# A change to a kernel

A Trainium2 kernel in raw Bass. Each change is traced through the code before it is run; then its result is given, and at the end why.

## The inputs

From the reference program:

~~~python
D_MODEL = 1024
BATCH = 1
SEQ = 256
DEPTH = 2
N_MIXERS = 2
N_ATTN_LAYERS = (DEPTH + 1) // 2
N_HGRN_LAYERS = DEPTH // 2
DILATED_GROUPS = ((128, 1), (512, 4), (2048, 16))
N_GROUPS = len(DILATED_GROUPS)
ATTN_HEADS = 8
ATTN_HEAD_DIM = D_MODEL // ATTN_HEADS
ATTN_WIDTH = ATTN_HEADS * ATTN_HEAD_DIM
NUM_BUCKETS = 32
MAX_DISTANCE = 2048
HGRN_HEADS = 8
HGRN_KDIM = 128
HGRN_VDIM = D_MODEL // HGRN_HEADS
HGRN_FWD = HGRN_HEADS * HGRN_KDIM
HGRN_CHUNK = 64
FFN_HIDDEN = ((8 * D_MODEL // 3 + 255) // 256) * 256
RMS_EPS = 1e-6
kernel_name = "hybrid_dilated_attn_hgrn2_swiglu_adaln"
_drawn_inputs = setup_inputs
def setup_inputs(seed: int = 0) -> dict:
    key = jax.random.key(seed)
    ks = jax.random.split(key, 20)
    f32 = jnp.float32
    def nrm(k, shape, fan_in, mult=1.0):
        return jax.random.normal(k, shape, f32) * (mult * fan_in ** -0.5)
    def gain(k, shape):
        return 1.0 + 0.05 * jax.random.normal(k, shape, f32)
    return {
        "x": jax.random.normal(ks[0], (BATCH, SEQ, D_MODEL), f32),
        "c": jax.random.normal(ks[1], (BATCH, D_MODEL), f32),
        "rel_bias": 0.5 * jax.random.normal(ks[2], (NUM_BUCKETS, N_GROUPS * ATTN_HEADS), f32),
        "ada_w": nrm(ks[3], (DEPTH, D_MODEL, 6 * D_MODEL), D_MODEL, 0.5),
        "ada_b": 0.02 * jax.random.normal(ks[4], (DEPTH, 6 * D_MODEL), f32),
        "norm_mix": gain(ks[5], (DEPTH, D_MODEL)),
        "norm_ffn": gain(ks[6], (DEPTH, D_MODEL)),
        "attn_w_qkv": nrm(ks[7], (N_ATTN_LAYERS, D_MODEL, N_GROUPS * 3 * ATTN_WIDTH), D_MODEL),
        "attn_w_out": nrm(ks[8], (N_ATTN_LAYERS, ATTN_WIDTH, D_MODEL), ATTN_WIDTH),
        "attn_q_gain": gain(ks[9], (N_ATTN_LAYERS, N_GROUPS, ATTN_HEAD_DIM)),
        "attn_k_gain": gain(ks[10], (N_ATTN_LAYERS, N_GROUPS, ATTN_HEAD_DIM)),
        "hgrn_w_in": nrm(ks[11], (N_HGRN_LAYERS, D_MODEL, 2 * HGRN_FWD + 2 * D_MODEL), D_MODEL),
        "hgrn_w_out": nrm(ks[12], (N_HGRN_LAYERS, D_MODEL, D_MODEL), D_MODEL),
        "hgrn_gnorm": gain(ks[13], (N_HGRN_LAYERS, HGRN_VDIM)),
        "hgrn_lower_bounds": jax.random.normal(ks[14], (DEPTH, HGRN_FWD), f32),
        "ffn_w1": nrm(ks[15], (DEPTH, D_MODEL, FFN_HIDDEN), D_MODEL),
        "ffn_w3": nrm(ks[16], (DEPTH, D_MODEL, FFN_HIDDEN), D_MODEL),
        "ffn_w2": nrm(ks[17], (DEPTH, FFN_HIDDEN, D_MODEL), FFN_HIDDEN),
    }
def setup_inputs(seed=0):
    import zlib
    import numpy as np
    out = dict(_drawn_inputs(seed))
    spreads = {}
    factors = {'norm_mix': 4.039,
     'attn_q_gain': 8.0,
     'attn_k_gain': 8.0,
     'hgrn_gnorm': 5.375,
     'hgrn_lower_bounds': 3.429,
     'norm_ffn': 3.932}
    for name, (base, spread) in spreads.items():
        noise = np.random.default_rng([zlib.crc32(name.encode()), seed]).standard_normal(out[name].shape)
        drawn = base * np.exp(spread * noise) if base else spread * noise
        out[name] = __import__('jax').numpy.asarray(drawn.astype(out[name].dtype))
    for name, factor in factors.items():
        out[name] = (out[name] * factor).astype(out[name].dtype)
    return out
~~~

## The kernel

This version passes the check below. Parts that the changes do not touch are left out, as marked.

~~~python
from contextlib import ExitStack
import numpy as np
import concourse.bass as bass
from concourse import mybir
ALU = mybir.AluOpType
ACT = mybir.ActivationFunctionType
AX_X = mybir.AxisListType.X
F32 = mybir.dt.float32
F32R = mybir.dt.float32r
I32 = mybir.dt.int32
P = 128
SEQ = 256
D = 1024
KC = D // P
T = SEQ // P
HEADS = 8
GROUPS = ((128, 1), (512, 4), (2048, 16))
NG = len(GROUPS)
BUCKETS = 32
MAX_DISTANCE = 2048
F = ((8 * D // 3 + 255) // 256) * 256
FC = 256
NF = F // FC
EPS = 1e-6
MASKED = -1e30
UNIT = 2048
RAW = 6
# ... lines 28 to 34 left out
ADA_RING = 2
ADA_BLOCKS = 6 * D // ADA_COLS
ORDER0 = (0, 2, 4, 1, 3, 5, 6, 7, 8)
ADA_FFN0 = 8 * KC
# ... lines 39 to 42 left out
M_FFN0 = M_OUT0 + 4
M_IN = M_FFN0 + 3 * NF
M_OUT1 = M_IN + 16
M_FFN1 = M_OUT1 + 4
# ... lines 47 to 74 left out
def hybrid_trunk(nc, a, out):
    TABLE = 2 * P + P - 1
    GH = NG * HEADS
    with ExitStack() as ctx:
# ... lines 79 to 82 left out
        bank = [ctx.enter_context(nc.psum_tensor(f"bank{i}", [P, 512], F32)) for i in range(8)]
        ring_at = -(-nc.sbuf_base // 32) * 32
        ring = sb("ring", [P, RAW * UNIT])
        raw = nc.alloc_sbuf_tensor_at("raw", [P, RAW, UNIT], F32, offset=ring_at)
        wlo = nc.alloc_sbuf_tensor_at("wlo", [P, RAW, UNIT], F32R, offset=ring_at)
# ... lines 88 to 91 left out
        hT_hi = sb("hT_hi", [P, KC, SEQ], F32R)
        hT_lo = sb("hT_lo", [P, KC, SEQ], F32R)
        oT_hi = sb("oT_hi", [P, KC, SEQ], F32R)
        oT_lo = sb("oT_lo", [P, KC, SEQ], F32R)
# ... lines 96 to 99 left out
        cols = sb("cols", [P, 80])
        cact = sb("cact", [P, KC])
        mod_a = sb("mod_a", [P, 2, 2, KC])
        mod_b = sb("mod_b", [P, 2, 2, KC])
        lb = sb("lb", [P, 2, KC])
        lbd = sb("lbd", [P, KC])
        small = sb("small", [P, 64])
        eps = sb("eps", [P, 1])
# ... lines 108 to 111 left out
        def part(at, shape):
            v = arena[:, at:at + int(np.prod(shape))]
            if len(shape) > 1:
                names = "abcd"[:len(shape)]
                v = v.rearrange(f"p ({' '.join(names)}) -> p {' '.join(names)}",
                                **{k: n for k, n in zip(names, shape)})
            return v
        hT = part(0, [KC, SEQ])
        xn = part(3072, [T, D])
# ... lines 121 to 127 left out
        bias = part(12800, [2, NG, SEQ])
# ... lines 129 to 139 left out
        gates = xn
        nat = part(5120, [T, 512])
        rE = part(6144, [2, 1024])
        rZ = part(8192, [2, 1024])
        rV = part(10240, [T, 1024])
        Am = part(12288, [3, 512])
        sq = sb("sq", [P, T, 512])
        diagonal = sb("diagonal", [P, P], I32)
        levels = part(13824, [(LEVELS - 1) * P // 2]).bitcast(I32)
# ... lines 149 to 154 stand in the diff
            c = (48 if kc >= 4 else 56) + kc % 4
            return small[:, c:c + 1]
        def hidT(v, n):
            return v[:, 2 * (n % 4):2 * (n % 4) + 2, :]
        scratch = nc.dram_tensor("bias_rows", (GH, TABLE), F32, kind="Internal").ap()
        raw_in = [sem(f"raw_in{i}") for i in range(RAW)]
        ada_in = [sem(f"ada_in{i}") for i in range(ADA_RING)]
# ... lines 162 to 174 stand in the diff
            yres_t y_first y_half newton
            r_nat r_tr r_tev r_fg r_k r_ln r_lk r_S r_G r_D r_E r_q r_mm r_A r_zero r_X r_o r_oev r_osq r_ored r_oln r_orstd
            r_on r_otr r_ohi r_olo""".split()
        s = {n: sem(n) for n in names}
        block = ctx.enter_context(nc.Block())
        def cols_of(w, c0, n, k0, nk):
            return w.rearrange("(k p) n -> p k n", p=P)[:, k0:k0 + nk, c0:c0 + n]
        def pieces(m):
            if m < M_OUT0:
                pr, j = divmod(m, QU)
# ... lines 185 to 189 left out
                k0 = 4 * (j % 2)
# ... lines 191 to 199 left out
            layer, r = (0, m - M_FFN0) if m < M_IN else (1, m - M_FFN1)
# ... lines 201 to 233 left out
        def _(sp):
# ... lines 235 to 266 left out
            for m in range(3, UNITS):
                if m == M_FFN0 + 8:
                    sp.wait_ge(s["att_nm"], 2 * HEADS)
                    sp.dma_start(levels, a["pair_masks"][:, P:]).then_inc(s["masks_in"], 16)
                load_unit(m)
                if m == RAW - 1:
                    sp.wait_ge(s["tab_cp"], 1)
                    sp.dma_start(scratch, tabT).then_inc(s["tab_out"], 16)
                if m in (RAW + 2, RAW + 3):
                    sp.wait_ge(s["tab_out"], 16)
                    sp.wait_ge(s["first_sum"], 2 * KC - 1)
                    load_bias(sp, m - RAW - 2)
                if m == 20:
                    sp.dma_start(diagonal[:], a["pair_masks"][:, 0:P]).then_inc(s["masks_in"], 16)
# ... lines 281 to 292 stand in the diff
            pool.memset(ones[:], 1.0).then_inc(s["pool_setup"], 1)
            pool.memset(eps[:], EPS).then_inc(s["pool_setup"], 1)
            pool.memset(rel3, 0.0).then_inc(s["pool_setup"], 1)
            pool.wait_ge(s["pool_setup"], 1)
            pool.affine_select(out=ident[:], in_=ident[:], compare_op=ALU.not_equal, fill=1.0, base=0,
                               pattern=[[-1, P]], channel_multiplier=1).then_inc(s["pool_setup"], 1)
            pool.memset(tiny[:], 1e-37).then_inc(s["pool_setup"], 1)
            for name, r0, nr in ROWS:
                src = a[name].rearrange(ROW_AP[name], d=P)
                pool.dma_start(rows[r0:r0 + nr, :], src).then_inc(s["rows_in"], 16)
            src = a["ada_b"][0:1, 0:2 * D].rearrange("a (k d) -> (a k) d", d=P)
            pool.dma_start(rows[BIAS0:BIAS0 + 2 * KC, :], src).then_inc(s["rows_in"], 16)
            pool.wait_ge(s["pool_setup"], 4)
# ... lines 306 to 310 left out
            def ada_load(n):
                layer, b, k = n // (ADA_BLOCKS * KC), n // KC % ADA_BLOCKS, n % KC
                if k == 0:
# ... lines 314 to 320 left out
                    pool.dma_start(acc[0:1, blk % 2, :], a["ada_b"][layer:layer + 1, b * ADA_COLS:(b + 1) * ADA_COLS]
                                   ).then_inc(s[f"adab_in{blk % 2}"], 16)
                if n == 2 * KC:
                    pool.wait_ge(s["first_sum"], 2 * KC - 1)
                if n >= 2 * KC + ADA_RING:
# ... lines 326 to 333 stand in the diff
                if LEVELS * half + level > 2:
                    pool.wait_ge(s["r_q"], LEVELS * half + level - 2)
                if level < LEVELS:
# ... lines 337 to 339 left out
                    pool.tensor_tensor(v(E)[:, :, 0, :], mid, v(Gk)[:, :, 0, :], ALU.subtract)
                    i = pool.tensor_tensor(v(E)[:, :, 1, :], v(G)[:, :, 1, :], mid, ALU.subtract)
                else:
                    v = lambda y: y.rearrange("p (h t n) -> p h t n", t=2, n=P)
                    end = v(G)[:, :, 0, P - 1:P].to_broadcast([P, 4, P])
                    pool.tensor_tensor(v(E)[:, :, 0, :], end, v(Gk)[:, :, 0, :], ALU.subtract)
                    i = pool.tensor_copy(v(E)[:, :, 1, :], v(G)[:, :, 1, :])
                i.then_inc(s["r_D"], 1)
# ... lines 348 to 353 stand in the diff
                ada_load(n)
        PURE = PAIRS * QU
        def chunk_end(n):
            if n < 3:
                return 4 + n
            pr, c = divmod(n, 5)
# ... lines 360 to 377 left out
        LATE = 4 * (PAIRS - 1)
# ... lines 379 to 382 left out
        def width(J):
            return 384 * (head_tile(J)[1] + 1)
        def probs(J):
            if J == LATE + 2:
                return part(6144, [768]), part(6912, [768])
            at = 384 if J == LATE + 1 else 0
# ... lines 389 to 398 left out
            return bank[b[J]][:, 384:512] if J in b else bank[7][:, 0:P]
        def mixed_bank(half, t):
            return bank[(4 if half else 6) + t]
# ... lines 402 to 414 stand in the diff
                for name, value in high:
                    pe.wait_ge(s[name], value)
# ... lines 417 to 423 stand in the diff
                            pe.wait_ge(s[name], value)
                    mm = product(lhs_lo, w[0], t, False, last)
                    if t == 0 and tile_done is not None:
                        mm.then_inc(s[tile_done], 1)
                if block_done is not None:
                    mm.then_inc(s[block_done], 1)
# ... lines 430 to 439 stand in the diff
                    mm.then_inc(s["xn_tr"], 1)
            def first_units(q, m, dst):
                for t in range(T):
                    for j in range(2):
                        n = 4 * q + 2 * t + j + 1
                        unit(m + j, hT_hi, hT_lo, 4, 4 * j, 512, dst, j == 0, j == 1, tiles=(t,),
                             high=[("xn_hi", n)], low=[("xn_lo", n)])
# ... lines 447 to 450 left out
                    if q == 2:
                        pe.wait_ge(s["yres_t"], 4 * (q - 1) + 3)
# ... lines 453 to 456 left out
            def reduce_task(r):
# ... lines 458 to 464 left out
                src = acc[:, blk % 2, :]
                if kind == "row":
                    mm = nc.tensor.matmul(bank[7][:], ones[:], src[:, half:half + 512], start=True, stop=True)
                else:
                    for j in range(kind):
                        mm = nc.tensor.matmul(bank[7][:, j:j + 1], src[:, j * P:(j + 1) * P], ones[:, 0:1],
                                              start=True, stop=True)
                mm.then_inc(s["ada_red"], 1)
            def first_reduce(half, dst):
                pe.wait_ge(s["first_sum"], KC * (half + 1) - 1)
                for j in range(KC):
                    mm = nc.tensor.matmul(dst[:, j:j + 1], acc[:, half, j * P:(j + 1) * P], ones[:, 0:1],
# ... lines 477 to 627 left out
            Y = [[bank[0], bank[1]], [bank[2], bank[3]]]
# ... lines 629 to 656 left out
            def ffn(f, base):
                q = 2 * f + 1
                first_units(q, base, [[bank[0]], [bank[1]]])
                for r in range(TRIPLE, 3 * NF - TRIPLE):
# ... lines 661 to 667 left out
                    if kind == 0 and j == NF - 1:
                        pe.wait_ge(s["f_lo"], NF * f + NF - 2)
# ... lines 670 to 672 left out
                    for t in range(T):
                        if t:
                            hidden_transposes(f, hidden_after(r))
                        if kind < 2:
                            unit(base + r, hT_hi, hT_lo, 4, 4 * kind, 512, [[gate_bank(j, 0)], [gate_bank(j, 1)]],
                                 kind == 0, kind == 1, tiles=(t,))
# ... lines 679 to 688 stand in the diff
                    if j == NF - TRIPLE:
                        hidden_transposes(f, NF - 1)
                if f == 0:
                    for j in last[:-1]:
                        last_unit(j, 1)
                    last_unit(NF - 1, 1, ks=(0,))
# ... lines 695 to 703 stand in the diff
                n = NF * f + jt
                pe.wait_ge(s["f_hid"], n + 1)
                if n:
                    pe.wait_ge(s["f_lo"], n)
                for k in range(2):
                    for t in range(T):
                        mm = nc.tensor.transpose(hidden_bank(jt)[:, k * SEQ + t * P:k * SEQ + (t + 1) * P],
                                                 hid[:, t, k * P:(k + 1) * P], ident[:])
                mm.then_inc(s["f_tr"], 1)
            ffn(0, M_FFN0)
            def rec_transposes(n):
# ... lines 715 to 718 left out
                for h in range(4):
                    for t in range(T):
                        mm = nc.tensor.transpose(bank[6 + h // 2][:, h % 2 * SEQ + t * P:h % 2 * SEQ + (t + 1) * P],
                                                 nat[:, t, h * P:(h + 1) * P], ident[:])
                mm.then_inc(s["r_tr"], 1)
            def rec_product(half, o):
                level = o - 1
                dst = bank[4 + o % 2]
# ... lines 727 to 737 left out
                for h in range(4):
                    if o < 2:
                        tok = slice(h * SEQ + o * P, h * SEQ + (o + 1) * P)
                        mm = nc.tensor.matmul(dst[:, h * P:(h + 1) * P], k_[:, tok], q_[:, tok], start=True, stop=True)
                        continue
                    if level == LEVELS:
                        mm = nc.tensor.matmul(dst[:, h * P:(h + 1) * P], k_[:, h * SEQ:h * SEQ + P],
                                              q_[:, h * SEQ + P:(h + 1) * SEQ], start=True, stop=True)
                        continue
                    for t in range(T):
# ... lines 748 to 750 left out
                        if n >= 32:
                            for first in range(0, P, 2 * n):
                                late = slice(tok.start + first + n, tok.start + first + 2 * n)
                                early = slice(tok.start + first, tok.start + first + n)
                                mm = nc.tensor.matmul(y[first:first + n, first // 2:first // 2 + n], k_[:, early],
# ... lines 756 to 759 left out
                        mm = nc.tensor.matmul(y, k_[:, tok], cols_t, start=True, stop=True)
# ... lines 761 to 820 left out
        def _(act):
            count = {}
            def copy(dst, src):
                return nc.scalar.activation(dst, src, ACT.Copy)
            def round_unit(m):
                if m >= UNITS:
                    return
                act.wait_ge(raw_in[m % RAW], need[m])
                if m >= SPL and m not in spare_hi:
                    act.wait_ge(s["pe_unit"], m - SPL + 1)
                copy(hi_of(m), raw[:, m % RAW, :]).then_inc(s["rounded"], 1)
            def ada_row(r):
                blk, _, half = TASKS[r]
# ... lines 834 to 868 stand in the diff
                act.wait_ge(s["h0_aff"], 2 * half + t + 1)
                copy(hT_hi[:, 4 * half:4 * half + 4, cut], hT[:, 4 * half:4 * half + 4, cut]).then_inc(s["xn_hi"], 1)
            act.wait_ge(s["c_t"], 1)
            nc.scalar.activation(cact[:], bank[0][:, 0:KC], ACT.Silu).then_inc(s["cact_s"], 1)
            nc.scalar.preload_act_table_set("natural_log_exp_and_others")
            for t in range(T):
                norm_stats(0, t)
                if t == 0:
                    act.wait_ge(s["newton"], 3)
                    nc.scalar.activation(xn[:, 0], x[:, 0], ACT.Copy, scale=small[:, 2:3]).then_inc(s["xn_s"], 1)
            act.wait_ge(s["newton"], 6)
            nc.scalar.activation(xn[:, 1], x[:, 1], ACT.Copy, scale=small[:, 3:4]).then_inc(s["xn_s"], 1)
            for t in range(T):
                for g in range(2):
                    act.wait_ge(s["xn_tr"], 2 * t + g + 1)
# ... lines 884 to 886 left out
            copy(tabT, bank[2][0:GH, 0:TABLE]).then_inc(s["tab_cp"], 1)
            act.wait_ge(s["half_in"], 32)
            copy(whi[:, 0, 0:UNIT // 2], raw[:, 0, 0:UNIT // 2]).then_inc(s["half_rounded"], 1)
# ... lines 890 to 911 left out
            def qk_evac(n, which):
# ... lines 913 to 917 left out
                dst, src = view((qT, kT)[which][:, pr % 2, g, :]), view(qk_bank(n, which)[:])
                if which == 0:
                    src = src[:, :, ::-1]
# ... lines 921 to 936 left out
            def att_evac(J):
                act.wait_ge(s["att_tr"], J + 1)
                if J:
                    act.wait_ge(s["att_pv"], before(J))
                if head_tile(J)[1]:
                    copy(probs(J)[1][:, 0:512], score_bank(J)[:])
                    i = copy(probs(J)[1][:, 512:768], wide_bank(J)[:, 0:256])
                else:
                    i = copy(probs(J)[1], score_bank(J)[:, 0:384])
                i.then_inc(s["pt_ev"], 1)
# ... lines 947 to 982 left out
            att_evac(LATE)
            att_evac(LATE + 1)
            att_evac(LATE + 2)
            att_out(LATE)
            att_out(LATE + 1)
            round_unit(M_FFN0)
# ... lines 989 to 996 stand in the diff
                nc.scalar.preload_act_table(ACT.Silu)
                norm_round(2 * f + 1, 1)
                for r in range(1, 3 * NF - 1):
                    kind, j = ffn_step(r)
                    round_unit(base + r + AHEAD)
                    if f == 0:
                        for task in tasks_at(M_FFN0 + r):
# ... lines 1004 to 1008 left out
                    if jt is not None:
                        n = NF * f + jt
                        act.wait_ge(s["f_tr"], n + 1)
                        if n >= 4:
                            act.wait_ge(s["pe_unit"], base_of(n - 4) + 1)
                        copy(hidT(oT_hi, n), hidden_bank(jt)[:].rearrange("p (k t) -> p k t", k=2)
                             ).then_inc(s["f_hi"], 1)
# ... lines 1016 to 1134 left out
        def _(dve):
            def fp(v):
                return v.bitcast(F32)
            def split_unit(m):
                if m >= UNITS:
                    return
                dve.wait_ge(s["rounded"], m + 1)
                nc.vector.tensor_tensor(wlo[:, m % RAW, :], raw[:, m % RAW, :], fp(hi_of(m)), ALU.subtract
                                        ).then_inc(s["split"], 1)
# ... lines 1144 to 1163 left out
            def first_modulation(half):
                dve.wait_ge(s["mod_red"], half + 1)
                at = 48 if half else 56
                src = bank[7][:, 0:KC]
                if half == 0:
                    src = small[:, 48:56]
# ... lines 1170 to 1178 left out
            def first_affine(half, t):
                cut = slice(t * P, (t + 1) * P)
# ... lines 1181 to 1187 left out
                nc.vector.tensor_tensor(v(hT_lo), v(hT), fp(v(hT_hi)), ALU.subtract).then_inc(s["xn_lo"], 1)
            def ada_evac(r):
                blk, kind, half = TASKS[r]
                layer = blk // ADA_BLOCKS
                dve.wait_ge(s["ada_red"], r + 1)
                src = bank[7][:, 0:KC]
# ... lines 1194 to 1206 left out
            done = [0]
            def refine(y, ss, n, c, inv):
                v, w = small[:, c:c + n], small[:, c + n:c + 2 * n]
                nc.vector.tensor_scalar(v, ss, -0.5 * inv, -0.5 * EPS, ALU.mult, ALU.add)
                nc.vector.tensor_tensor(w, y, y, ALU.mult).then_inc(s["newton"], 1)
                dve.wait_ge(s["newton"], done[0] + 1)
                nc.vector.tensor_tensor(w, w, v, ALU.mult).then_inc(s["newton"], 1)
                dve.wait_ge(s["newton"], done[0] + 2)
                nc.vector.scalar_tensor_tensor(out=y, in0=w, scalar=1.5, in1=y, op0=ALU.add, op1=ALU.mult
                                               ).then_inc(s["newton"], 1)
                dve.wait_ge(s["newton"], done[0] + 3)
                done[0] += 3
            def norm_refine(q, t):
# ... lines 1220 to 1236 stand in the diff
                    v = lambda y: y[:, 4 * g:4 * g + 4, t * P:(t + 1) * P]
                    nc.vector.tensor_tensor(v(hT_lo), v(hT), fp(v(hT_hi)), ALU.subtract).then_inc(s["xn_lo"], 1)
            def boundary(q, base, late_head=False):
                residual(q - 1, base - 1, range(2))
# ... lines 1241 to 1250 left out
            def residual(q, last_unit, blocks):
                g = gate[:, q % 2, :]
                for b in blocks:
                    t, c = divmod(b, 2)
                    if b == 0:
                        dve.wait_ge(s["y_first"], q + 1)
                    if b >= 2 and q == 3:
# ... lines 1258 to 1270 stand in the diff
            norm_refine(0, 0)
            first_sum(0, 2)
            norm_refine(0, 1)
            first_sum(0, 3)
            dve.wait_ge(s["cols_t"], 1)
            nc.vector.tensor_copy(cols[:, 0:NROWS], bank[1][:, 0:NROWS]).then_inc(s["cols_s"], 1)
            dve.wait_ge(s["cols_s"], 1)
            nc.vector.tensor_scalar(cols[:, GAIN0:GAIN0 + NG], cols[:, GAIN0:GAIN0 + NG], float(P) ** -0.5, None,
                                    ALU.mult).then_inc(s["cols_s"], 1)
# ... lines 1280 to 1355 left out
            def att_out(J):
                h, qt = head_tile(J)
                dve.wait_ge(s["ot_hi"], J + 1)
                cut = slice(qt * P, (qt + 1) * P)
# ... lines 1360 to 1381 left out
            split_unit(M_OUT0 + 2)
# ... lines 1383 to 1386 left out
            split_unit(M_OUT0 + 3)
            att_out(LATE)
            att_out(LATE + 1)
            split_unit(M_FFN0)
# ... lines 1391 to 1397 stand in the diff
                    kind, j = ffn_step(r)
                    split_unit(base + r + AHEAD)
                    jt = hidden_after(r)
                    if jt is not None:
                        n = NF * f + jt
                        dve.wait_ge(s["f_hi"], n + 1)
                        nc.vector.tensor_tensor(hidT(oT_lo, n), hidden_bank(jt)[:].rearrange("p (k t) -> p k t", k=2),
                                                fp(hidT(oT_hi, n)), ALU.subtract).then_inc(s["f_lo"], 1)
                    if kind == 1:
# ... lines 1407 to 1410 left out
                        for t in range(T):
                            i = nc.vector.tensor_tensor(hid[:, t], gate_bank(j, t)[:, FC:2 * FC], sil[:, t], ALU.mult)
                        i.then_inc(s["f_hid"], 1)
                    for n in range(*ada_in_ffn(f, r)):
                        ada_op(n)
                    if f == 0:
                        for task in tasks_at(M_FFN0 + r):
# ... lines 1418 to 1424 stand in the diff
                if half == 0:
                    dve.wait_ge(s["lb_s"], 1)
                    nc.vector.tensor_scalar(lb[:, 1, :], lb[:, 0, :], -1.0, 1.0, ALU.mult, ALU.add
# ... lines 1428 to 1431 left out
                for h in range(4):
                    c = 4 * half + h
                    cut = slice(h * SEQ, (h + 1) * SEQ)
# ... lines 1435 to 1438 left out
                nc.vector.tensor_scalar(rk[half], forget, -1.0, 1.0, ALU.mult, ALU.add).then_inc(s["r_k"], 1)
                dve.wait_ge(s["r_k"], half + 1)
                dve.wait_ge(s["r_ln"], half + 1)
                for h in range(4):
                    for t in range(T):
                        cut = slice(h * SEQ + t * P, h * SEQ + (t + 1) * P)
# ... lines 1445 to 1464 left out
            def rec_take(half, o):
# ... lines 1466 to 1470 left out
                if o < 2:
                    dst = Am[:, o].rearrange("p (h t) -> p h t", h=4)
                    v = lambda y: y
                else:
                    n = gh(o - 1)
                    dst = Am[:, 0:2].rearrange("p t (g b two h) -> p (t g) b two h", g=4, two=2, h=n)[:, :, :, 1, :]
                    v = lambda y: y.rearrange("p g (b h) -> p g b h", h=n)
                m, blocks = (diagonal[:], 4) if o < 2 else (levels[:, (o - 2) * 64:(o - 1) * 64], 8)
# ... lines 1479 to 1487 left out
            def rec_gate(half, t):
# ... lines 1489 to 1494 left out
                for h in range(4):
                    cut = slice((4 * half + h) * P, (4 * half + h + 1) * P)
# ... lines 1497 to 1500 left out
            def rec_out_rest(half, t):
                dve.wait_ge(s["r_ohi"], 2 * half + t + 1)
                cut = slice(t * P, (t + 1) * P)
# ... lines 1504 to 1533 left out
            split_unit(M_OUT1 + 2)
            for t in range(T):
                rec_squares(1, t)
            for t in range(T):
                rec_gate(1, t)
            split_unit(M_OUT1 + 3)
# ... lines 1540 to 1546 stand in the diff
        ("hgrn_lower_bounds", 46, 16), ("hgrn_gnorm", 62, 1)]
ROW_AP = {"norm_mix": "a (k d) -> (a k) d", "norm_ffn": "a (k d) -> (a k) d",
          "attn_q_gain": "a g d -> (a g) d", "attn_k_gain": "a g d -> (a g) d",
          "hgrn_lower_bounds": "a (k d) -> (a k) d", "hgrn_gnorm": "a d -> a d"}
# ... lines 1551 to 1595 left out
~~~

## The check

Each version is built for the chip and then run in the instruction-level simulator with its race detector on. The run must end, and the outputs must be finite and agree with the reference within bounds. A version can fail by a data race, a semaphore race, a deadlock, NaN or inf, wrong values, a read of memory that it has not written, or a refusal by the build. The simulator fills memory that was never written with NaN and refuses most reads of bytes that still belong to an earlier tile.

## Change 1, to the kernel above

~~~diff
--- before.py
+++ after.py
@@ -149,6 +149,9 @@
         spare_hi = {M_FFN0 + 1: nc.alloc_sbuf_tensor_at("spare0", [P, UNIT], F32R, offset=arena_at + 4 * 9216),
                     M_IN + 1: nc.alloc_sbuf_tensor_at("spare1", [P, UNIT], F32R, offset=arena_at + 4 * 7168),
                     M_FFN1 + 1: nc.alloc_sbuf_tensor_at("spare2", [P, UNIT], F32R, offset=arena_at + 4 * 6144)}
+        def split_of(m):
+            second = [n for n in sorted(spare_hi) if n <= m]
+            return ("split_second", len(second)) if m in spare_hi else ("split", m + 1 - len(second))
         def hi_of(m):
             return spare_hi[m][:, :] if m in spare_hi else whi[:, m % SPL, :]
         def first_shift(kc):
@@ -162,13 +165,13 @@
         first_in = [sem(f"first_in{i}") for i in range(2 * FIRST)]
         bias_in = [sem(f"bias_in{i}") for i in range(2)]
         names = """x_in c_in rows_in masks_in rel_in tab_out out_done half_in
-            rounded split pe_unit half_rounded
+            rounded split split_second pe_unit half_rounded
             pool_setup
             c_t cols_t cols_s cact_s lbd_s lb_s
             first_sum first_mm mod_red mod_sum mod_ev
             ada_used ada_red ada_ev adab_in0 adab_in1 ada_zero h0_raw h0_aff
             tab_mm tab_cp
-            xn_ssq xn_ln xn_rstd xn_s xn_tr xn_aff xn_aff_s xn_hi xn_lo res
+            xn_ssq xn_b xn_ln xn_rstd xn_s xn_tr xn_aff xn_aff_s xn_hi xn_lo res
             qk_sq qk_red qk_ln qk_rstd qk_norm qk_tr qk_tev v_ev
             att_s att_m att_nm att_p att_rs att_pn att_tr pt_ev att_pv ot_hi ot_ev
             f_sil f_hid f_tr f_hi f_lo
@@ -281,12 +284,11 @@
                 for h in range(2, HEADS):
                     if m == QU * (h // 2 + 1) + 4 * (h % 2):
                         load_bias(sp, h)
-            for b in range(2 * T):
-                t, c = divmod(b, 2)
+            blocks = [(0, 0, 512), (0, 512, 512), (1, 0, 512), (1, 512, 256), (1, 768, 256)]
+            for b, (t, c, n) in enumerate(blocks):
                 sp.wait_ge(s["res"], 4 * 3 + b + 1)
-                sp.dma_start(out[0, t * P:(t + 1) * P, c * 512:(c + 1) * 512], x[:, t, c * 512:(c + 1) * 512]
-                             ).then_inc(s["out_done"], 16)
-            sp.wait_ge(s["out_done"], 16 * 2 * T)
+                sp.dma_start(out[0, t * P:(t + 1) * P, c:c + n], x[:, t, c:c + n]).then_inc(s["out_done"], 16)
+            sp.wait_ge(s["out_done"], 16 * len(blocks))
         @block.gpsimd
         def _(pool):
             pool.memset(ident[:], 0.0).then_inc(s["pool_setup"], 1)
@@ -326,8 +328,15 @@
                     pool.wait_ge(s["ada_used"], n - 2 * KC - ADA_RING + 1)
                 pool.dma_start(ada_w[:, n % ADA_RING], a["ada_w"][layer, k * P:(k + 1) * P, b * ADA_COLS:(b + 1) * ADA_COLS]
                                ).then_inc(ada_in[n % ADA_RING], 16)
+            def split_second(m):
+                pool.wait_ge(s["rounded"], m + 1)
+                pool.tensor_tensor(wlo[:, m % RAW, :], raw[:, m % RAW, :], hi_of(m).bitcast(F32), ALU.subtract
+                                   ).then_inc(s["split_second"], 1)
             for n in range(2 * KC, ADA_FFN1):
+                if n == ADA_FFN0 + ADA_RING:
+                    split_second(M_FFN0 + 1)
                 ada_load(n)
+            split_second(M_IN + 1)
             def rec_diff(half, level):
                 E, G, Gk = rE[:, level % 2], rG[half], rGk[half]
                 pool.wait_ge(s["r_G"], half + 1)
@@ -348,6 +357,7 @@
             for half in range(2):
                 for level in range(1, LEVELS + 1):
                     rec_diff(half, level)
+            split_second(M_FFN1 + 1)
             pool.wait_ge(s["r_q"], 2 * LEVELS)
             pool.wait_ge(s["r_mm"], 2 * PRODUCTS)
             for n in range(ADA_FFN1, 2 * ADA_BLOCKS * KC):
@@ -402,13 +412,13 @@
         @block.tensor
         def _(pe):
             def unit(m, lhs_hi, lhs_lo, nk, k0, n, dst, first, last, tiles=range(T), tile_done=None, ks=None,
-                     cols=None, block_done=None, high=(), low=()):
+                     cols=None, at=0, block_done=None, high=(), low=()):
                 w = [v.rearrange("p (k n) -> p k n", k=nk) for v in (hi_of(m), wlo[:, m % RAW, :])]
                 def product(lhs, w, t, start, stop):
                     for k in ks or range(nk):
                         for c in cols or range(len(dst[t])):
-                            mm = nc.tensor.matmul(dst[t][c][:, 0:n], lhs[:, k0 + k, t * P:(t + 1) * P],
-                                                  w[:, k, c * 512:c * 512 + n],
+                            mm = nc.tensor.matmul(dst[t][c][:, at:at + n], lhs[:, k0 + k, t * P:(t + 1) * P],
+                                                  w[:, k, c * 512 + at:c * 512 + at + n],
                                                   start=start and k == 0, stop=stop and k == nk - 1)
                     return mm
                 pe.wait_ge(s["rounded"], m + 1)
@@ -417,7 +427,8 @@
                 for t in tiles:
                     product(lhs_hi, w[0], t, first, False)
                     if t == tiles[0]:
-                        pe.wait_ge(s["split"], m + 1)
+                        name, value = split_of(m)
+                        pe.wait_ge(s[name], value)
                     product(lhs_hi, w[1], t, False, False)
                     if t == tiles[0]:
                         for name, value in low:
@@ -430,10 +441,10 @@
                 if t == T - 1 and (ks is None or nk - 1 in ks) and cols is None:
                     mm.then_inc(s["pe_unit"], 1)
             def norm_t(q, t):
-                pe.wait_ge(s["xn_s"], 2 * q + t + 1)
                 if q and t:
                     pe.wait_ge(s["ada_ev"], pv[1])
                 for g in range(2):
+                    pe.wait_ge(s["xn_s"], 4 * q + 2 * t + g - 1 if q else t + 1)
                     for k in range(4):
                         c = (4 * g + k) * P
                         mm = nc.tensor.transpose(bank[4 + 2 * t + g][:, k * P:(k + 1) * P], xn[:, t, c:c + P], ident[:])
@@ -679,10 +690,10 @@
                         else:
                             unit(base + r, hidT(oT_hi, n), hidT(oT_lo, n), 2, 0, 512, Y, j == 0, False, tiles=(t,),
                                  high=[("f_hi", n + 1)], low=[("f_lo", n + 1)])
-                def last_unit(j, t, **part_of):
-                    n = NF * f + j
-                    unit(base + 2 * NF + j, hidT(oT_hi, n), hidT(oT_lo, n), 2, 0, 512, Y, False, j == NF - 1,
-                         tiles=(t,), high=[("f_hi", n + 1)], low=[("f_lo", n + 1)], **part_of)
+                def last_unit(j, t, n=512, **part_of):
+                    i = NF * f + j
+                    unit(base + 2 * NF + j, hidT(oT_hi, i), hidT(oT_lo, i), 2, 0, n, Y, False, j == NF - 1,
+                         tiles=(t,), high=[("f_hi", i + 1)], low=[("f_lo", i + 1)], **part_of)
                 last = range(NF - TRIPLE, NF)
                 for j in last:
                     last_unit(j, 0, tile_done="y_first" if j == NF - 1 else None)
@@ -695,9 +706,9 @@
                     norm_t(2, 0)
                     last_unit(NF - 1, 1, ks=(1,))
                 else:
-                    for c in range(2):
+                    for c, n, at in ((0, 512, 0), (1, 256, 0), (1, 256, 256)):
                         for j in last:
-                            last_unit(j, 1, cols=(c,), block_done="y_half" if j == NF - 1 else None)
+                            last_unit(j, 1, cols=(c,), n=n, at=at, block_done="y_half" if j == NF - 1 else None)
             def hidden_transposes(f, jt):
                 if jt is None:
                     return
@@ -834,35 +845,47 @@
                 layer, what = divmod(blk, ADA_BLOCKS)
                 act.wait_ge(s["ada_red"], r + 1)
                 copy(gate[:, what // 5, half:half + 512], bank[7][:]).then_inc(s["ada_ev"], 1)
-            def rsqrt(dst, src, ln_sem, out_sem, n, scale):
-                nc.scalar.activation(dst, src, ACT.Ln, bias=eps[:, 0:1], scale=scale).then_inc(s[ln_sem], 1)
+            def rsqrt(dst, src, ln_sem, out_sem, n, scale, bias=eps[:, 0:1]):
+                nc.scalar.activation(dst, src, ACT.Ln, bias=bias, scale=scale).then_inc(s[ln_sem], 1)
                 act.wait_ge(s[ln_sem], n + 1)
                 nc.scalar.activation(dst, dst, ACT.Exp, scale=-0.5).then_inc(s[out_sem], 1)
             def norm_stats(q, t):
                 if q:
-                    act.wait_ge(s["res"], 4 * (q - 1) + 2 * (t + 1))
-                else:
-                    act.wait_ge(s["x_in"], 16)
-                    act.wait_ge(s["pool_setup"], 5)
-                if q or t:
-                    act.wait_ge(s["xn_ssq"], 2 * q + t)
-                junk = part(2048, [D]) if q else sq[:, :, :].rearrange("p a b -> p (a b)")
-                nc.scalar.activation(junk, x[:, t], ACT.Square, accum_out=small[:, t:t + 1]
-                                     ).then_inc(s["xn_ssq"], 1)
-                act.wait_ge(s["xn_ssq"], 2 * q + t + 1)
-                rsqrt(small[:, 2 + t:3 + t], small[:, t:t + 1], "xn_ln", "xn_rstd", 2 * q + t, 1.0 / D)
+                    n = 4 * q + 2 * t - 2
+                    for c in range(2):
+                        act.wait_ge(s["res"], 4 * (q - 1) + 2 * t + c + 1)
+                        act.wait_ge(s["xn_ssq"], n + c)
+                        nc.scalar.activation(part(2048, [512]), x[:, t, c * 512:(c + 1) * 512], ACT.Square,
+                                             accum_out=small[:, t + 8 * c:t + 8 * c + 1]).then_inc(s["xn_ssq"], 1)
+                        act.wait_ge(s["xn_ssq"], n + c + 1)
+                        if c == 0:
+                            nc.scalar.activation(small[:, 10 + t:11 + t], small[:, t:t + 1], ACT.Identity,
+                                                 bias=eps[:, 0:1], scale=1.0 / D).then_inc(s["xn_b"], 1)
+                    act.wait_ge(s["xn_b"], 2 * (q - 1) + t + 1)
+                    rsqrt(small[:, 2 + t:3 + t], small[:, 8 + t:9 + t], "xn_ln", "xn_rstd", 2 * q + t, 1.0 / D,
+                          small[:, 10 + t:11 + t])
+                    return
+                act.wait_ge(s["x_in"], 16)
+                act.wait_ge(s["pool_setup"], 5)
+                if t:
+                    act.wait_ge(s["xn_ssq"], t)
+                nc.scalar.activation(sq[:, :, :].rearrange("p a b -> p (a b)"), x[:, t], ACT.Square,
+                                     accum_out=small[:, t:t + 1]).then_inc(s["xn_ssq"], 1)
+                act.wait_ge(s["xn_ssq"], t + 1)
+                rsqrt(small[:, 2 + t:3 + t], small[:, t:t + 1], "xn_ln", "xn_rstd", t, 1.0 / D)
             def norm_round(q, t):
                 layer, sub = q // 2, q % 2
                 cut = slice(t * P, (t + 1) * P)
                 act.wait_ge(s["xn_tr"], 4 * q + 2 * t + 2)
-                for kc in range(4, KC):
+                for kc in range(4, 6):
                     i = nc.scalar.activation(hT[:, kc, cut], bank[5 + 2 * t][:, (kc - 4) * P:(kc - 3) * P],
                                              ACT.Identity, bias=mod_b[:, layer, sub, kc:kc + 1],
                                              scale=mod_a[:, layer, sub, kc:kc + 1])
                 i.then_inc(s["xn_aff_s"], 1)
-                act.wait_ge(s["xn_aff"], 2 * (q - 1) + t + 1)
+                act.wait_ge(s["xn_aff"], 4 * (q - 1) + 2 * t + 1)
                 copy(hT_hi[:, 0:4, cut], hT[:, 0:4, cut]).then_inc(s["xn_hi"], 1)
                 act.wait_ge(s["xn_aff_s"], 2 * (q - 1) + t + 1)
+                act.wait_ge(s["xn_aff"], 4 * (q - 1) + 2 * t + 2)
                 copy(hT_hi[:, 4:8, cut], hT[:, 4:8, cut]).then_inc(s["xn_hi"], 1)
             def first_round(half, t):
                 cut = slice(t * P, (t + 1) * P)
@@ -989,8 +1012,8 @@
             att_out(LATE + 2)
             att_exp(LATE + 3)
             round_unit(M_FFN0 + 1)
+            att_evac(LATE + 3)
             norm_stats(1, 0)
-            att_evac(LATE + 3)
             att_out(LATE + 3)
             def ffn(f, base):
                 after_tile_0(2 * f + 1, base)
@@ -1220,17 +1243,35 @@
                 dve.wait_ge(s["xn_rstd"], 2 * q + t + 1)
                 refine(small[:, 2 + t:3 + t], small[:, t:t + 1], 1, 4 + 2 * t, 1.0 / D)
             def norm_scale(q, t):
-                norm_refine(q, t)
-                nc.vector.tensor_scalar(xn[:, t], x[:, t], small[:, 2 + t:3 + t], None, ALU.mult
-                                        ).then_inc(s["xn_s"], 1)
+                n = 4 * q + 2 * t - 2
+                dve.wait_ge(s["xn_ssq"], n + 2)
+                dve.wait_ge(s["xn_b"], 2 * (q - 1) + t + 1)
+                y, v, w = (small[:, c + t:c + t + 1] for c in (2, 4, 6))
+                nc.vector.scalar_tensor_tensor(out=v, in0=small[:, 8 + t:9 + t], scalar=1.0 / D, in1=small[:, 10 + t:11 + t],
+                                               op0=ALU.mult, op1=ALU.add)
+                dve.wait_ge(s["xn_rstd"], 2 * q + t + 1)
+                nc.vector.scalar_tensor_tensor(out=w, in0=y, scalar=-0.5, in1=y, op0=ALU.mult, op1=ALU.mult
+                                               ).then_inc(s["newton"], 1)
+                dve.wait_ge(s["newton"], done[0] + 1)
+                nc.vector.tensor_tensor(w, w, v, ALU.mult).then_inc(s["newton"], 1)
+                dve.wait_ge(s["newton"], done[0] + 2)
+                nc.vector.scalar_tensor_tensor(out=y, in0=w, scalar=1.5, in1=y, op0=ALU.add, op1=ALU.mult
+                                               ).then_inc(s["newton"], 1)
+                dve.wait_ge(s["newton"], done[0] + 3)
+                done[0] += 3
+                for g in range(2):
+                    cut = slice(g * 512, (g + 1) * 512)
+                    nc.vector.tensor_scalar(xn[:, t, cut], x[:, t, cut], y, None, ALU.mult).then_inc(s["xn_s"], 1)
             def norm_affine(q, t):
                 layer, sub = q // 2, q % 2
-                dve.wait_ge(s["xn_tr"], 4 * q + 2 * t + 1)
-                for kc in range(4):
-                    i = nc.vector.tensor_scalar(hT[:, kc, t * P:(t + 1) * P], bank[4 + 2 * t][:, kc * P:(kc + 1) * P],
-                                                mod_a[:, layer, sub, kc:kc + 1], mod_b[:, layer, sub, kc:kc + 1],
-                                                ALU.mult, ALU.add)
-                i.then_inc(s["xn_aff"], 1)
+                for g, ks in enumerate((range(4), range(6, 8))):
+                    dve.wait_ge(s["xn_tr"], 4 * q + 2 * t + g + 1)
+                    for kc in ks:
+                        i = nc.vector.tensor_scalar(hT[:, kc, t * P:(t + 1) * P],
+                                                    bank[4 + 2 * t + g][:, kc % 4 * P:(kc % 4 + 1) * P],
+                                                    mod_a[:, layer, sub, kc:kc + 1], mod_b[:, layer, sub, kc:kc + 1],
+                                                    ALU.mult, ALU.add)
+                    i.then_inc(s["xn_aff"], 1)
             def norm_rest(q, t):
                 for g in range(2):
                     dve.wait_ge(s["xn_hi"], 4 * q + 2 * t + g + 1)
@@ -1258,13 +1299,18 @@
                         dve.wait_ge(s["y_half"], b - 1)
                     elif b == 2:
                         dve.wait_ge(s["pe_unit"], last_unit + 1)
-                    cut = slice(c * 512, (c + 1) * 512)
                     n = 4 * q + b
                     if n >= 2:
                         dve.wait_ge(s["res"], n - 1)
-                    nc.vector.tensor_tensor(sq[:, b % 2], bank[b][:], g[:, cut], ALU.mult).then_inc(s["yres_t"], 1)
-                    dve.wait_ge(s["yres_t"], n + 1)
-                    nc.vector.tensor_tensor(x[:, t, cut], x[:, t, cut], sq[:, b % 2], ALU.add).then_inc(s["res"], 1)
+                    for at, width in ((0, 256), (256, 256)) if (q, b) == (3, 3) else ((0, 512),):
+                        if at:
+                            dve.wait_ge(s["y_half"], 3)
+                            n += 1
+                        cut = slice(c * 512 + at, c * 512 + at + width)
+                        y = sq[:, b % 2, at:at + width]
+                        nc.vector.tensor_tensor(y, bank[b][:, at:at + width], g[:, cut], ALU.mult).then_inc(s["yres_t"], 1)
+                        dve.wait_ge(s["yres_t"], n + 1)
+                        nc.vector.tensor_tensor(x[:, t, cut], x[:, t, cut], y, ALU.add).then_inc(s["res"], 1)
             dve.wait_ge(s["cact_s"], 1)
             first_sum(0, 0)
             first_sum(0, 1)
@@ -1391,7 +1437,6 @@
             att_out(LATE + 2)
             att_max(LATE + 3)
             att_normalise(LATE + 3)
-            split_unit(M_FFN0 + 1)
             def ffn(f, base):
                 boundary(2 * f + 1, base, late_head=f == 0)
                 for r in range(1, 3 * NF - 1):
@@ -1418,7 +1463,6 @@
                             if TASKS[task][0] != 5:
                                 ada_evac(task)
             ffn(0, M_FFN0)
-            split_unit(M_IN + 1)
             boundary(2, M_IN)
             def rec_gates(half):
                 dve.wait_ge(s["r_tev"], 2 * half + 1)
@@ -1540,7 +1584,6 @@
             for t in range(T):
                 rec_out_rest(1, t)
             split_unit(M_FFN1)
-            split_unit(M_FFN1 + 1)
             ffn(1, M_FFN1)
             residual(3, UNITS - 1, range(4))
 ROWS = [("norm_mix", 8, 16), ("norm_ffn", 24, 16), ("attn_q_gain", 40, 3), ("attn_k_gain", 43, 3),
~~~

### Trace

1. Hunks in order.
 - `split_of` maps a unit to a semaphore and a count.
 - New semaphores `split_second` and `xn_b`.
 - Output DMAs go from four to five; they touch `res` and `out_done`.
 - Pool gains `split_second(m)`, which touches `raw`, `wlo`, the spare slots and `rounded`; it is called for M_FFN0+1, M_IN+1 and M_FFN1+1.
 - `unit` gains `at`, and its split wait changes.
 - `norm_t` waits on `xn_s` per group.
 - `last_unit` gains `n`; the final tile runs as 512, 256 and 256 columns, in banks 2, 3 and 3.
 - `rsqrt` gains `bias`; `norm_stats` works in halves over `small` columns 0, 1 and 8 to 11.
 - `norm_round` keeps kc 4 and 5; DVE takes kc 6 and 7 from bank 5+2t.
 - `att_evac(LATE + 3)` moves before `norm_stats(1, 0)`.
 - `norm_scale` is rewritten; `residual` splits its last block; three DVE `split_unit` calls go.

2. Do the split counts match? DVE used to increment `split` once per unit in order, and now skips the three spare units. For M_FFN0: no spare is at or below it, value M_FFN0+1, as before. For M_FFN0+1: `("split_second", 1)`. For M_FFN0+2: m+1-1 = M_FFN0+2, which is the number of DVE splits through that unit. After M_IN+1 two are subtracted, after M_FFN1+1 three. Pool issues its three in ascending order. The counts agree.

3. Are Pool's operands legal and ready? `pool.wait_ge(s["rounded"], m + 1)` follows ACT's copy, itself behind `raw_in`. The output `wlo` overlays `raw` element for element, as the DVE form did. All operands are SBUF, and each core handles its own partitions. PE waits `split_second` before reading `w[1]`. The later overwrite of a slot has to follow PE's read, which follows Pool's. `load_unit` is left out.

4. Can Pool block? Its first call is at n == 64+2 = 66, so loads 16 to 65 are already issued. ADA_FFN0 = 64 is named as the start of the FFN's operations, so attention should need only n < 64; `ada_in_ffn` itself is left out. ACT rounds M_FFN0+1 before the FFN, then Pool goes on. The second call is after the loads below ADA_FFN1 and before `rec_diff`, whose input `r_G` comes later than M_IN+1. The third follows the last `rec_diff`; spare2 lies over `rE` (arena 6144 to 8192), so ACT's rounding there already has to follow `rE`'s readers, and those do not need Pool's later loads. No cycle appears in the printed lines.

5. `xn_ssq`: q=0 gives 2. For q=1, t=0, n = 2: waits 2, then 3, then 3, then 4. For t=1, n = 4. For q=3, t=1, n = 12, ending at 14 = 2+12. `xn_b` is one per tile: q=1, t=0 waits 1; q=3, t=1 waits 6. The statistics wait `res` 1 and 2 for the halves of tile 0, each half being one residual block.

6. Arithmetic: column 10+t = ss0/D + eps, and Ln takes ss1/D plus that bias, so Exp(-0.5·) gives the inverse root. DVE forms v = ss1/D + b, w = -0.5y², w·v, y(1.5+w): the same Newton step. Is v ready for w·v? It is followed by another DVE op whose completion is waited for by `newton`; the Trainium skill, on VectorE's drain, says that a semaphore or one intervening DVE op removes the stale read. Both are present. Three increments match `done[0] += 3`. v and w now use columns 4+t and 6+t, which do not meet 8 to 11. Other users of 8 to 11 may sit in left-out lines.

7. The junk tile is arena 2048 to 2560, between `hT` (ends 2048) and `xn` (starts 3072), inside the former range. Moving `att_evac(LATE + 3)` earlier makes ACT wait for `att_tr` LATE+4 before the statistics; `att_normalise(LATE + 3)` already precedes DVE's boundary. The PE order is left out, as is the probability address.

8. `xn_s`: q=0 gives 2 from ACT. PE at q=1 waits 3, 4, 5, 6; at q=2 it waits 7 to 10; at q=3 the last is 12+2+1-1 = 14 = 2+12. Each group g transposes columns 512g to 512g+511, the half counted. Both halves follow the refine, so a first-half wait still covers earlier DVE and ACT reads of banks 4+2t and 5+2t.

9. `xn_aff`: two per tile from q=1. ACT at q=1, t=0 waits 1 for hT 0:4, then `xn_aff_s` 1 and `xn_aff` 2 before hT 4:8. For q=3, t=1: 11 and 12. Index: kc=6 reads bank columns 256 to 383, where the g=1 transposes put k=2. Values and order are right.

10. Does that read meet ACT in one bank? ACT reads kc 4 and 5 (columns 0:256) of bank 5+2t after `xn_tr` 4q+2t+2; DVE reads 256:512 after the same count. Nothing orders the two. The Trainium skill's PSUM page says such reads collide on silicon even at disjoint columns. As byte accesses they are two reads, disjoint, so a detector working on bytes has nothing to report. One working on banks would. This remains open.

11. Final unit: for c=1, at=256, weights are columns 768:1024 of 1024 and the destination is bank 3, 256:512. `start` stays False and every half gets all its k and j. `y_half` is 1, 2, 3. Residual b=2 waits 1, b=3 waits 2, then 3 for the second half. n=15: `res` 14 covers the older use of `sq[:,1]`; `yres_t` 16, then n=16 and 17. `res` ends at 17. SP waits 13 to 17 and `out_done` 80 = 5·16. All close.

12. At `y_half` 2, DVE reads bank 3 0:256 while PE goes on writing 256:512. The bytes are disjoint and the read half is final, so values cannot change by byte. It is again one bank shared by two engines without order, this time with a write, which the PSUM page calls a collision. If the simulator tests banks, this or step 10 fails.

13. Weighing: every count, slice and formula followed closes. The only fault found is same-bank overlap at disjoint columns, in steps 10 and 12, which is a hazard on silicon but not an access to shared bytes. The riskiest access is DVE's read of `bank[3][:, 0:256]`; its data is closed by `dve.wait_ge(s["y_half"], b - 1)`. The forecast is a pass, with a bank conflict as the main alternative.

Verdict before the run: it passes the check (chance of passing: 64 in 100).

### Result

The version failed with a data race.

~~~text
PsumBankConflict: PSUM bank conflict (core 0): Activation READ(bank5) and the earlier DVE READ(bank5) both use PSUM bank 5, partitions 0-31, and nothing orders them: the earlier instruction is DVE instruction #359 and engine Activation is only synchronized with DVE instructions through #352.
Prior Instruction I-7530 : DVE TensorScalarPtr out=[dt.float32@arena_51_set+1792:[[14336, 128], [1, 128]]] in=[dt.float32@bank5_set+384:[[512, 128], [1, 128]], dt.float32@mod_a_set+15:[[32, 128], [1, 1]], dt.float32@mod_b_set+15:[[32, 128], [1, 1]]] op0=AluOpType.mult reverse0=False op1=AluOpType.add reverse1=False apply_transpose=False is_tensor_scalar_addr=False is_scalar_tensor_tensor=False is_tensor_tensor_scan=False negate_second_output=False  update:S[xn_aff]++1
Current Instruction I-6113 : ACT Activation wait:S[xn_tr]>=6 out=[dt.float32@arena_51_set+1024:[[14336, 128], [1, 128]]] in=[dt.float32@bank5_set:[[512, 128], [1, 128]], dt.float32@mod_b_set+12:[[32, 128], [1, 1]], dt.float32@mod_a_set+12:[[32, 128], [1, 1]], 0] func=ActivationFunctionType.Identity 
~~~

## Trying a fix

Step 10 found this: DVE's kc 7 read of `bank5` (offset 384) and ACT's kc 4 read (offset 0, `xn_tr` 6, so q=1, t=0) lack order. ACT must follow `xn_aff`'s second count. Step 12 names the same slip in bank 3; PE must follow `yres_t` 16.

~~~diff
--- before.py
+++ after.py
@@ -708,4 +708,6 @@
                 else:
                     for c, n, at in ((0, 512, 0), (1, 256, 0), (1, 256, 256)):
+                        if at:
+                            pe.wait_ge(s["yres_t"], 4 * 3 + 4)
                         for j in last:
                             last_unit(j, 1, cols=(c,), n=n, at=at, block_done="y_half" if j == NF - 1 else None)
@@ -878,4 +880,7 @@
                 cut = slice(t * P, (t + 1) * P)
                 act.wait_ge(s["xn_tr"], 4 * q + 2 * t + 2)
+                act.wait_ge(s["xn_aff"], 4 * (q - 1) + 2 * t + 1)
+                copy(hT_hi[:, 0:4, cut], hT[:, 0:4, cut]).then_inc(s["xn_hi"], 1)
+                act.wait_ge(s["xn_aff"], 4 * (q - 1) + 2 * t + 2)
                 for kc in range(4, 6):
                     i = nc.scalar.activation(hT[:, kc, cut], bank[5 + 2 * t][:, (kc - 4) * P:(kc - 3) * P],
@@ -883,8 +888,5 @@
                                              scale=mod_a[:, layer, sub, kc:kc + 1])
                 i.then_inc(s["xn_aff_s"], 1)
-                act.wait_ge(s["xn_aff"], 4 * (q - 1) + 2 * t + 1)
-                copy(hT_hi[:, 0:4, cut], hT[:, 0:4, cut]).then_inc(s["xn_hi"], 1)
                 act.wait_ge(s["xn_aff_s"], 2 * (q - 1) + t + 1)
-                act.wait_ge(s["xn_aff"], 4 * (q - 1) + 2 * t + 2)
                 copy(hT_hi[:, 4:8, cut], hT[:, 4:8, cut]).then_inc(s["xn_hi"], 1)
             def first_round(half, t):
~~~

ACT now reads bank 5+2t only after DVE's last read there, and DVE needs only `xn_tr` to get that far, so the moved wait closes no cycle. PE's last block follows product 16, which needs only `y_half` 2. Counts stay as they were. The risk is a fault hidden later: the Pool splits with the left-out `load_unit`, or other users of `small` 8 to 11. Chance of passing: 71 in 100.

The patched version stopped with an error in the simulator.

~~~text
RuntimeError: I-5593: start=False matmul into bank3 outside an open accumulation group in that PSUM bank (none started, already stopped, or the data belongs to another group): missing start=True?
~~~

### A second try, on top of the first

The first fault is gone; one that it hid, outside both steps, now shows. The message names `bank3` and a matmul with start=False outside an open group. `last_unit` passes `j == NF - 1` as `last` on every block, so block (1, 256, 0) ends with stop=True and closes bank 3's group. Block (1, 256, 256) then adds with start=False. The change's split brought this about: one block per bank stopped once before. start=True would clear the bank's bits and lose the sum, so only the block whose columns end at 512 may stop. DVE's first read of bank 3 would then fall inside the open group; it can wait for `y_half` 3 instead. PE's wait for `yres_t` 16 must go, because that product now waits for PE's last block.

~~~diff
--- before.py
+++ after.py
@@ -693,5 +693,6 @@
                 def last_unit(j, t, n=512, **part_of):
                     i = NF * f + j
-                    unit(base + 2 * NF + j, hidT(oT_hi, i), hidT(oT_lo, i), 2, 0, n, Y, False, j == NF - 1,
+                    unit(base + 2 * NF + j, hidT(oT_hi, i), hidT(oT_lo, i), 2, 0, n, Y, False,
+                         j == NF - 1 and part_of.get("at", 0) + n == 512,
                          tiles=(t,), high=[("f_hi", i + 1)], low=[("f_lo", i + 1)], **part_of)
                 last = range(NF - TRIPLE, NF)
@@ -708,6 +709,4 @@
                 else:
                     for c, n, at in ((0, 512, 0), (1, 256, 0), (1, 256, 256)):
-                        if at:
-                            pe.wait_ge(s["yres_t"], 4 * 3 + 4)
                         for j in last:
                             last_unit(j, 1, cols=(c,), n=n, at=at, block_done="y_half" if j == NF - 1 else None)
@@ -1299,5 +1298,5 @@
                         dve.wait_ge(s["y_first"], q + 1)
                     if b >= 2 and q == 3:
-                        dve.wait_ge(s["y_half"], b - 1)
+                        dve.wait_ge(s["y_half"], 2 * b - 3)
                     elif b == 2:
                         dve.wait_ge(s["pe_unit"], last_unit + 1)
~~~

Bank 3's group stays open through both 256-column blocks and stops once. `2 * b - 3` gives 1 for bank 2 and 3 for bank 3, so DVE reads bank 3 only after PE's last write, and no wait of PE on `yres_t` remains there. The split residual and the five output DMAs stay. The risk is a group rule that tracks columns rather than the bank, or another fault in left-out lines. Chance of passing: 80 in 100.

The patched version passed the check.

The run confirms both patches together; it was not run on a chip. They cure the two same-bank overlaps and the early stop. ACT's kc 4 and 5 no longer overlap DVE's reads of that bank, and DVE's first product of bank 3 no longer overlaps PE's last block. The first try's "PE must follow `yres_t` 16" is false: `2 * b - 3` puts DVE after PE instead. Its "needs only `y_half` 2" leaves out `res` 14. Its "ACT must follow" names one of two possible orders: DVE's reads after ACT's would also order the pair in bank 5+2t. Its "DVE needs only `xn_tr` to get that far" rests partly on the left-out lines of `boundary`; the passing run met no deadlock there. No run tested the bank 3 wait alone, nor a read inside the open group. The second patch gives up the change's read of bank 3's first half before the last block, so both parts of the split residual now follow `y_half` 3.

## Why change 1 failed

The first rule is in the message and in the Trainium skill's PSUM page: two engines on one bank and quadrant collide, read against read and disjoint columns included. Before the change ACT took kc 4 to 7 from bank 5+2t and DVE kc 0 to 3 from bank 4+2t, so they never shared a bank. DVE read bank 3 only after PE had filled all of it.

A chip would be harmed when the accesses coincide: that page reports wrong data for colliding reads and status 1004.

The second rule comes from the second message: for plain `matmul` calls like these, all on the same quadrants, once a matmul has stopped a bank's group, the simulator's group rule lets none with start=False continue that group, at other columns of the bank either. One stop after the bank's last column protected this before. The harm of the early stop is shown for the simulator only; the PSUM page measured no effect of `last_mm` on hardware.

The trace in hindsight. Step 10 found the exact pair and then left it open: "a detector working on bytes has nothing to report". Step 13 closed it as "not an access to shared bytes". A byte rule was assumed, although the check does not say that its race detector works on bytes, and the PSUM page, which step 10 cites, counts read against read.

Step 12 found a second such pair in bank 3 and called it a collision by the same page; step 13 dismissed it in the same way. No run reported that pair: the first conflict stopped the first run, and both patches put an order there.

Step 11 followed `start` ("`start` stays False") but not `stop`, and ended with "All close". The argument `j == NF - 1` in `last_unit` does not depend on `at`, so both blocks of 256 columns stopped bank 3's group. This was readable before the run. The patched version stops it only where `part_of.get("at", 0) + n == 512`. The counts in steps 2, 5, 8, 9 and 11 recount correctly.

To carry over. When a change divides one PSUM bank's columns between two engines on the same 32-partition quadrant, or lets one read a half while another still writes the other half there, look for a semaphore ordering the two accesses. Disjoint columns do not separate them, even when both accesses are reads. When it divides a bank's last matmuls by columns, check `stop` as well as `start`: for plain `matmul` calls like these, all on the same quadrants, the simulator's group rule lets only the last block of the group in that bank close it.
